# A change to a kernel

A Trainium2 kernel in raw Bass for eight cores. Each change is traced through the code before it is run; then its result is given, and at the end why.

## The inputs

From the reference program:

~~~python
D_MODEL = 1024
BATCH = 8
SEQ = 4096
DEPTH = 1
CHUNK = 64
Q_BLOCK = 128
MIX_WIDTH = D_MODEL
GLA_WIDTH = MIX_WIDTH // 2
DSA_WIDTH = MIX_WIDTH - GLA_WIDTH
GLA_HEADS = 4
GLA_DV = GLA_WIDTH // GLA_HEADS
GLA_DK = GLA_DV // 2
GLA_QK = GLA_HEADS * GLA_DK
GLA_LOWRANK = 16
GLA_TAU = 16.0
DSA_HEADS = 8
DSA_DH = DSA_WIDTH // DSA_HEADS
IDX_HEADS = 8
IDX_DIM = 64
TOPK_MAX = 256
D_FF = 2816
LN_EPS = 1e-5
RMS_EPS = 1e-6
DEEPNORM_ALPHA = (2.0 * DEPTH) ** 0.25
DEEPNORM_BETA = (8.0 * DEPTH) ** -0.25
IN_SPLITS = (GLA_QK, GLA_QK, GLA_WIDTH, GLA_WIDTH, GLA_LOWRANK,
             DSA_WIDTH, DSA_WIDTH, DSA_WIDTH, IDX_HEADS * IDX_DIM, IDX_DIM, IDX_HEADS)
IN_TOTAL = 2 * GLA_QK + 2 * GLA_WIDTH + GLA_LOWRANK + 3 * DSA_WIDTH + IDX_HEADS * IDX_DIM + IDX_DIM + IDX_HEADS
def setup_inputs(seed: int = 0) -> dict:
    key = jax.random.key(seed)
    ks = jax.random.split(key, 17)
    nrm = lambda k, shape, fan_in, gain=1.0: jax.random.normal(k, shape, jnp.float32) * (gain * fan_in ** -0.5)
    return {
        "x": jax.random.normal(ks[0], (BATCH, SEQ, D_MODEL), jnp.float32),
        "w_in": nrm(ks[1], (DEPTH, D_MODEL, IN_TOTAL), D_MODEL),
        "w_gla_a2": nrm(ks[2], (DEPTH, GLA_LOWRANK, GLA_QK), GLA_LOWRANK),
        "b_gla_a": 0.1 * jax.random.normal(ks[3], (DEPTH, GLA_QK), jnp.float32),
        "gla_norm_g": 1.0 + 0.02 * jax.random.normal(ks[4], (DEPTH, GLA_DV), jnp.float32),
        "w_out": nrm(ks[5], (DEPTH, MIX_WIDTH, D_MODEL), MIX_WIDTH, DEEPNORM_BETA),
        "ffn1_w_gu": nrm(ks[6], (DEPTH, D_MODEL, 2 * D_FF), D_MODEL),
        "ffn1_w_down": nrm(ks[7], (DEPTH, D_FF, D_MODEL), D_FF, DEEPNORM_BETA),
        "ffn2_w_gu": nrm(ks[8], (DEPTH, D_MODEL, 2 * D_FF), D_MODEL),
        "ffn2_w_down": nrm(ks[9], (DEPTH, D_FF, D_MODEL), D_FF, DEEPNORM_BETA),
        "ln1_g": 1.0 + 0.02 * jax.random.normal(ks[10], (DEPTH, D_MODEL), jnp.float32),
        "ln1_b": 0.02 * jax.random.normal(ks[11], (DEPTH, D_MODEL), jnp.float32),
        "ln2_g": 1.0 + 0.02 * jax.random.normal(ks[12], (DEPTH, D_MODEL), jnp.float32),
        "ln2_b": 0.02 * jax.random.normal(ks[13], (DEPTH, D_MODEL), jnp.float32),
        "ln3_g": 1.0 + 0.02 * jax.random.normal(ks[14], (DEPTH, D_MODEL), jnp.float32),
        "ln3_b": 0.02 * jax.random.normal(ks[15], (DEPTH, D_MODEL), jnp.float32),
    }
~~~

## The kernel

This version passes the check below. Parts that the changes do not touch are left out, as marked.

~~~python
from contextlib import ExitStack
import numpy as np
import concourse.bass as bass
import concourse.mybir as mybir
from concourse.alu_op_type import AluOpType as ALU
from concourse.bass_utils import run_bass_kernel_spmd
F32 = mybir.dt.float32
BF16 = mybir.dt.bfloat16
AF = mybir.ActivationFunctionType
AX = mybir.AxisListType
D = 1024
DFF = 2816
NFC = 22
SEQ = 4096
NCORES = 8
STK = 512
ALPHA = 2.0 ** 0.25
C_FFN = 0.25 / ALPHA
C_MIX = 1.0 / ALPHA
# ... lines 20 to 28 left out
O_G1, O_D1, O_PJ, O_WO, O_G2, O_D2 = 0, 22, 34, 50, 54, 76
# ... lines 30 to 43 left out
FILLS = [("ik", 7, 1, 0), ("iq0", 1, 1, 0), ("iq1", 2, 0, 1), ("iq2", 0, 1, 0), ("iq3", 7, 0, 1), ("iw", 1, 0, 1),
         ("dq0", 2, 1, 0), ("dq1", 0, 1, 0), ("dq2", 7, 1, 0), ("dq3", 1, 1, 0), ("wt", 2, 0, 1),
         ("dk0", 0, 1, 0), ("dk1", 7, 1, 0), ("dk2", 1, 1, 0), ("dk3", 2, 1, 0),
         ("gq0", 0, 0, 1), ("gq1", 7, 0, 1), ("gk0", 1, 0, 1), ("gk1", 2, 0, 1)]
FILLS += [("gv%d" % t, (0, 7, 1, 2)[t], 1, 0) for t in range(4)]
FILLS += [("kt0", 0, 1, 0), ("kt1", 7, 0, 1)]
# ... lines 50 to 52 left out
CA = [sum(f[2] for f in FILLS[:n + 1]) for n in range(len(FILLS))]
CV = [sum(f[3] for f in FILLS[:n + 1]) for n in range(len(FILLS))]
TA, TV = CA[-1], CV[-1]
CHUNK_OF = {"ga": 0, "ik": 0, "iq": 1, "iw": 3, "dq": 4, "dk": 6, "gq": 8, "gk": 9, "gv": 10, "gg": 12, "dv": 14}
CHUNK_END = ["ik", "iq1", "iq3", "iw", "dq1", "dq3", "dk1", "dk3", "gq1", "gk1", None, "gv3", None, "gg3", None, "dv3"]
def build(T):
    NST = T // STK
# ... lines 60 to 78 left out
    res = sb("res", [128, 4, D], F32)
# ... lines 80 to 87 left out
    gb = sb("gb", [128, 2, D], F32)
# ... lines 89 to 110 left out
    th = [gub[:, 0:512], gub[:, 512:1024]]
# ... lines 112 to 132 left out
    lnvr, lnrs, lnnm = sm(56, 60), sm(60, 64), sm(64, 68)
# ... lines 134 to 138 left out
    psum = es.enter_context(nc.psum_tensor("ps", [128, 4096], F32))
    ps = [psum[:, i * 512:(i + 1) * 512] for i in range(8)]
# ... lines 141 to 155 left out
    a_xT, a_th, a_uc, a_nrm = sem("a_xT"), sem("a_th"), sem("a_uc"), sem("a_nrm")
    a_pj, a_gg, a_gaT, a_dln, a_dE = sem("a_pj"), sem("a_gg"), sem("a_gaT"), sem("a_dln"), sem("a_dE")
# ... lines 158 to 163 left out
    v_sg, v_mask, v_om, v_wo = sem("v_sg"), sem("v_mask"), sem("v_om"), sem("v_wo")
    l_init, l_v, l_ln, l_g, l_gs, l_aT, l_rs, l_gp = (sem("l_init"), sem("l_v"), sem("l_ln"), sem("l_g"), sem("l_gs"), sem("l_aT"),
                                                 sem("l_rs"), sem("l_gp"))
    block = es.enter_context(nc.Block())
    SLOTS = range(-1, NST + 1)
    def has_dsa(s):
        return 0 <= s < NST
    def ffns(s):
        return ([(s - 1, 1)] if s >= 1 else []) + ([(s + 1, 0)] if s + 1 < NST else [])
    FNO, LNO, TRO, LDO, STO = {}, {}, {}, {}, {}
    for s_ in SLOTS:
        if s_ >= 1:
            LNO[s_ - 1, 1] = len(LNO)
            TRO["y", s_ - 1] = len(TRO)
            LDO["h", s_ - 1] = len(LDO)
        for s2, k_ in ffns(s_):
            if k_ == 0:
                TRO["x", s2] = len(TRO)
                LDO["x", s2] = len(LDO)
            FNO[s2, k_] = len(FNO)
            LNO[s2, 2 * k_] = len(LNO)
            if k_ == 0:
                TRO["h", s2] = len(TRO)
    for s_ in SLOTS:
        for s2, k_ in ffns(s_):
            STO["o" if k_ else "h", s2] = len(STO)
    def rows(d, s):
        return d[s * STK:(s + 1) * STK, :].rearrange("(a p) d -> a p d", p=128)
    def n_rel(qb):
        return sum(8 * (q // 4 + 1) for q in range(qb))
    def n_kt(qb):
        return sum(q // 4 + 1 for q in range(qb))
    def n_kb(qb):
        return sum(q + 1 for q in range(qb))
    def n_vp(qb):
        return sum(q // 2 + 1 for q in range(qb))
# ... lines 200 to 213 stand in the diff
        for t in range(-1, 4):
            q = min(left, quota[t + 1] if t < 3 else left)
            if t == 2:
                q = max(0, left - last)
            qb = 4 * s + t
            main = [("y", t, 0, 0)] if t < 0 and s else []
            if t < 3:
                main += [("sel", t + 1, b, 7) for b in range(2 * (s + 1) + 1)]
            if t < 0:
                main += [("gA", t, 0, 10), ("gI", t, 0, 10)] + [("gO", t, i, 6) for i in range(4)] + [("gT", t, 0, 0)]
            else:
                main += [("att", t, u, 5) for u in range(qb + 1)] + [("pv", t, 0, 4)]
            want = sum(m[3] for m in main)
            f = min(1.0, q / want) if t < 3 else 1.0
            done = 0.0
            for kind, tt, i, n in main:
                k = min(int(done + n * f) - int(done), q)
                done += n * f
# ... lines 232 to 237 stand in the diff
                q -= k
                left -= k
            if t >= 0:
                us.append(("om", t, 0, 0))
        while left > 0:
            k = min(8, left)
            us.append(("tail", 4, 0, k))
            left -= k
        return us
    def events(s):
        ev, at = [], 0
        for n, (s2, k) in enumerate(ffns(s)):
            if k == 0:
                ev += [(at + c + 1, "xT", (s2, k), c) for c in range(8)]
                at += MM_XT
            ev += [(at + 16 * fc + 8, "th", (s2, k), fc) for fc in range(NFC)]
            ev += [(at + 16 * fc + 16, "uc", (s2, k), fc) for fc in range(NFC)]
            if k == 1 and len(ffns(s)) > 1:
                ev.append((at + 16 * NFC + 16, "xs", ffns(s)[1], 0))
            for dh in range(2):
# ... lines 258 to 272 stand in the diff
        return out
# ... lines 274 to 282 stand in the diff
            for o in range(34):
                first = 16 * o if o < O_D1 else 352 + (o - O_D1) // 6 * 88 + (o - O_D1) % 6 * 16
                todo.append((at_ + first, ("f", FNO[s2, k_], o, (O_G2 if k_ else O_G1) + o)))
            at_ += MM_FFN
        at_ = 0
        for kind_, t_, u_, n_ in units(s_):
            u_ = u_ - 1 if kind_ == "att" else 4 * s_ + t_
            if kind_ in ("att", "pv") and u_ >= 0 and u_ % 2 == 0:
                LOADS.append(("v", 4 * s_ + t_, u_ // 2, None))
            at_ += n_
            while todo and todo[0][0] < at_:
                LOADS.append(todo.pop(0)[1])
        LOADS += [w_ for _, w_ in todo]
    W = [w_ for w_ in LOADS if w_[0] != "v"]
    FIRST = {}
    for w_ in W:
        FIRST.setdefault(w_[3], len(FIRST))
    CAST = sorted(FIRST, key=lambda c: FIRST[c])
    WPOS = {w_[:3]: j_ for j_, w_ in enumerate(W)}
    VORD = [w_[1:3] for w_ in LOADS if w_[0] == "v"]
    def fill_wait(e, s, n):
        if FILLS[n][2]:
# ... lines 305 to 310 stand in the diff
                return m
        return None
    def chunk_read(e, j):
        kind, n, o, _c = W[j]
        if kind == "f" and o < O_D1:
            e.wait_ge(p_u, n * NFC + o + 1)
        elif kind == "f":
            d = o - O_D1
            if d % 6 == 5:
                e.wait_ge(p_dn, 8 * n + 4 * (d // 6) + 4)
# ... lines 321 to 330 left out
    def _(pe):
# ... lines 332 to 336 left out
        def turned(kind, s):
            tr = TRO[kind, s]
            if kind == "x":
                pe.wait_ge(d_xs, 16 * (s + 1))
            else:
                pe.wait_ge(a_nrm, 4 * (LNO[s, 0 if kind == "h" else 1] + 1))
            for c in range(8):
                if c >= 4:
                    pe.wait_ge(v_xT if c % 2 else a_xT, 4 * tr + (c - 4) // 2 + 1)
                for t4 in range(4):
                    o = ps[c % 4][:, t4 * 128:(t4 + 1) * 128]
                    if kind == "x":
                        ins = pe.matmul(o, xs[:, t4, c * 128:(c + 1) * 128], identb[:], start=t4 == 0, stop=t4 == 3)
                    else:
                        ins = pe.transpose(o, res[:, t4, c * 128:(c + 1) * 128], identf)
                ins.then_inc(p_tr, 1)
                yield
        def ffn(s, k):
            n = FNO[s, k]
            xT = xTs[s % 2]
# ... lines 357 to 359 left out
            for fc in range(NFC):
                f = n * NFC + fc
                wv = weights("f", n, fc).rearrange("p (c f) -> p c f", c=8)
# ... lines 363 to 365 left out
                for c in range(8):
                    ins = pe.matmul(ps[bg], wv[:, c, 0:128], xT[:, c, :], start=c == 0, stop=c == 7)
# ... lines 368 to 372 left out
                for c in range(8):
                    ins = pe.matmul(ps[bu], wv[:, c, 128:256], xT[:, c, :], start=c == 0, stop=c == 7)
# ... lines 375 to 379 left out
            for dh in range(2):
                for g in range(6):
                    wv = weights("f", n, O_D1 + 6 * dh + g).rearrange("p (i f) -> p i f", i=4)
                    for i in range(min(4, NFC - 4 * g)):
# ... lines 384 to 386 left out
                        for t4 in range(4):
                            if dh == 1 and fc == 0:
                                pe.wait_ge(v_res, 8 * n + t4 + 1)
                            ins = pe.matmul(ps[t4], aT[:, fc, t4 * 128:(t4 + 1) * 128], wv[:, i, :],
# ... lines 391 to 396 left out
        def stream(s):
            for s2, k in ffns(s):
                if k == 0:
                    if s2 >= 2:
                        pe.wait_ge(v_res, 8 * FNO[s2 - 2, 1] + 8)
                    yield from turned("x", s2)
                yield from ffn(s2, k)
        def projection(s):
            xT = xTs[s % 2]
# ... lines 406 to 411 left out
            wv = weights("p", s, 0).rearrange("p (c f) -> p c f", c=8)
            for c in range(8):
                ins = pe.matmul(ps[0], wv[:, c, 0:128], xT[:, c, :], start=c == 0, stop=c == 7)
            ins.then_inc(p_ga, 1)
            for n in range(len(FILLS)):
# ... lines 417 to 427 left out
                elif kind == "kt":
                    fill_wait(pe, s, FIX["gk1"])
# ... lines 430 to 435 left out
                elif kind == "iw":
                    wv = weights("p", s, CHUNK_OF[kind]).rearrange("p (c f) -> p c f", c=8)
                    for t4 in range(4):
                        for c in range(8):
                            ins = pe.matmul(ps[bank][:, t4 * 8:t4 * 8 + 8], xT[:, c, t4 * 128:(t4 + 1) * 128],
                                            wv[:, c, 0:8], start=t4 == 0 and c == 0, stop=t4 == 3 and c == 7)
                elif kind in ("gv", "gg", "dv"):
                    if name[2] != "0":
                        continue
                    for i in range(2):
                        wv = weights("p", s, CHUNK_OF[kind] + i).rearrange("p (c f) -> p c f", c=8)
                        for t4 in range(4):
# ... lines 448 to 451 left out
                            for c in range(8):
                                ins = pe.matmul(ps[b4][:, i * 256:(i + 1) * 256], xT[:, c, t4 * 128:(t4 + 1) * 128],
                                                wv[:, c, :], start=i == 0 and c == 0, stop=i == 1 and c == 7)
# ... lines 455 to 459 left out
                else:
                    p = int(name[2]) if len(name) > 2 else 1
                    wv = weights("p", s, CHUNK_OF[kind] + p // 2).rearrange("p (c f) -> p c f", c=8)
                    for c in range(8):
                        ins = pe.matmul(ps[bank], wv[:, c, p % 2 * 128:(p % 2 + 1) * 128], xT[:, c, :],
                                        start=c == 0, stop=c == 7)
                ins.then_inc(p_pj, 1)
                if name == "ik":
                    pe.wait_ge(a_gaT, s + 1)
                    for t4 in range(4):
# ... lines 470 to 475 stand in the diff
                        for t4 in range(4):
                            ins = pe.matmul(ps[5 + p][:, t4 * 128:(t4 + 1) * 128], spt[:, t4, p * 128:(p + 1) * 128],
                                            trin, start=t4 == 0, stop=t4 == 3)
                    ins.then_inc(p_dec, 1)
            for n in range(len(FILLS) - 4, len(FILLS)):
                fill_wait(pe, s, n)
            pe.wait_ge(a_dE, s + 1)
        def gla(s, kind, i):
            if kind == "gA":
                pe.wait_ge(a_acc, n_kt(4 * s + 1))
            for t4 in range(4) if kind != "gO" else (i,):
                gi = 4 * s + t4
                tsl = slice(t4 * 128, (t4 + 1) * 128)
                if kind == "gA":
# ... lines 490 to 493 left out
                elif kind == "gI":
# ... lines 495 to 499 left out
                elif kind == "gO":
# ... lines 501 to 517 left out
        def select(s, t4, b):
            qb = 4 * s + t4
            N = (qb + 1) * 128
            nb = 2 * (s + 1)
# ... lines 522 to 531 left out
            if b < nb:
# ... lines 533 to 590 left out
            qb = 4 * s + t4
            pe.wait_ge(v_om, qb + 1)
            for i in range(4):
                ins = pe.matmul(ps[4][:, i * 128:(i + 1) * 128], omx[:, i * 128:(i + 1) * 128], identb[:],
                                start=i == 0, stop=i == 3)
            ins.then_inc(p_om, 1)
        def wout(s):
            xT = xTs[s % 2]
            pe.wait_ge(a_gT, 4 * s + 4)
            pe.wait_ge(a_omT, 4 * s + 4)
# ... lines 601 to 614 stand in the diff
        pe.wait_ge(d_cf, 16)
        pe.wait_ge(v_id, 1)
# ... lines 617 to 625 stand in the diff
                elif kind == "att":
                    attend(s, t, i)
                elif kind == "pv":
                    pv(s, t, 4 * s + t)
                elif kind == "om":
                    om(s, t)
# ... lines 632 to 646 stand in the diff
            tr = TRO[kind, s]
            act.wait_ge(p_tr, 8 * tr + c + 1)
            dst = xTs[s % 2][:, c, :]
            if kind == "x":
                act.activation(dst, ps[c % 4], AF.Copy).then_inc(a_xT, 1)
            else:
# ... lines 653 to 671 stand in the diff
                act.wait_ge(p_u, f + 1)
                if i >= 2:
                    act.wait_ge(l_aT, f - 1)
                act.activation(uc[i % 2], ps[(1, 3)[i % 2]], AF.Copy).then_inc(a_uc, 1)
# ... lines 676 to 682 stand in the diff
                act.wait_ge(v_mask, 4 * s)
            act.wait_ge(p_ga, s + 1)
            act.activation(gaT, ps[0], AF.Copy).then_inc(a_gaT, 1)
            for n in range(len(FILLS)):
                name, bank, na, _nv = FILLS[n]
                kind = name.rstrip("0123456789")
                pv = ps[bank]
                if kind == "gg":
                    t4 = int(name[2])
                    act.wait_ge(p_pj, s * len(FILLS) + n + 1)
# ... lines 693 to 698 stand in the diff
                if kind == "ik":
                    dst = Kix[:, tok0:tok0 + STK]
                elif kind == "iq":
                    dst, pv = qi[:, :, int(name[2]), :], pv.rearrange("p (g q) -> p g q", g=16)
                elif kind == "dq":
                    dst = qT[:, int(name[2]), :]
                elif kind == "dk":
                    dst = Kc[:, int(name[2]), tok0:tok0 + STK]
                elif kind == "gv":
                    dst = vg[:, int(name[2]), :]
# ... lines 709 to 714 left out
                if name == "iq0":
                    act.wait_ge(v_dadd, s + 1)
                    act.activation(spt, spt, AF.Exp, scale=-1.0).then_inc(a_self, 1)
                    act.wait_ge(a_self, s + 1)
                    act.activation(spt, spt, AF.Ln, bias=one).then_inc(a_dln, 1)
                if name == "dq0":
# ... lines 721 to 725 left out
                    act.activation(E2, cum, AF.Exp, scale=-1.0).then_inc(a_dE, 1)
        def state(s, t4):
# ... lines 728 to 732 left out
            act.activation(Sbt[:, nxt, 0, :], Sst[:, 0, :], AF.Identity, scale=dlast[:, s % 2, 0, t4:t4 + 1])
            act.activation(Sbt[:, nxt, 1, :], Sst[:, 1, :], AF.Identity,
                           scale=dlast[:, s % 2, 1, t4:t4 + 1]).then_inc(a_Sb, 1)
        def gla(s, kind, i):
            if kind == "gI":
                for t4 in range(3):
                    state(s, t4)
            elif kind == "gO":
# ... lines 741 to 748 left out
            elif kind == "gT":
# ... lines 750 to 753 left out
        def select(s, t4, b):
# ... lines 755 to 759 left out
            if b < 2 * (s + 1):
                ncol = min(512, N - b // 2 * 512)
                for g in range(4):
# ... lines 763 to 766 left out
                    act.activation(rhb[:, i % 8, 0:ncol], ps[4 + i % 3][:, 0:ncol], AF.Relu,
                                   scale=wabs[:, t4, r, g:g + 1]).then_inc(a_rel, 1)
# ... lines 769 to 773 left out
        def attend(s, t4, u):
            u0 = n_kb(4 * s + t4)
            act.wait_ge(p_lg, u0 + u + 1)
            if u0 + u >= 2:
                act.wait_ge(p_pv, u0 + u - 1)
            act.activation(PT[:, u % 2, :], psum[:, 4 * 512:6 * 512], AF.Exp, scale=0.125).then_inc(a_exp, 1)
        def om(s, t4):
            act.wait_ge(p_om, 4 * s + t4 + 1)
            act.activation(xTs[s % 2][:, 4:8, t4 * 128:(t4 + 1) * 128], ps[4].rearrange("p (a t) -> p a t", a=4),
                           AF.Copy).then_inc(a_omT, 1)
        act.wait_ge(l_init, 1)
        act.wait_ge(d_cf, 16)
# ... lines 786 to 793 stand in the diff
                elif kind == "att":
                    attend(s, t, i)
                elif kind == "om":
                    om(s, t)
# ... lines 798 to 810 stand in the diff
        def after_own():
            dve.wait_ge(v_self, own[0])
        def mine(ins):
            ins.then_inc(v_self, 1)
            own[0] += 1
        def turned(kind, s, c):
            tr = TRO[kind, s]
            dve.wait_ge(p_tr, 8 * tr + c + 1)
            dst = xTs[s % 2][:, c, :]
            if kind == "x":
                dve.tensor_copy(dst, ps[c % 4]).then_inc(v_xT, 1)
            else:
                k = 0 if kind == "h" else 1
                dve.tensor_scalar(dst, ps[c % 4], lncol[:, k, 0, c:c + 1], lncol[:, k, 1, c:c + 1], ALU.mult,
                                  ALU.add).then_inc(v_xT, 1)
        def statistics(s, k):
            ln = LNO[s, k]
            if ln:
                dve.wait_ge(a_nrm, 4 * ln)
            for t4 in range(4):
                mine(dve.bn_stats(lnst[:, 12 * t4:12 * t4 + 6], res[:, t4, 0:512]))
                mine(dve.bn_stats(lnst[:, 12 * t4 + 6:12 * t4 + 12], res[:, t4, 512:1024]))
            after_own()
            for t4 in range(4):
                mine(dve.bn_aggr(lnmv[:, t4, :], lnst[:, 12 * t4:12 * t4 + 12]))
            after_own()
            dve.tensor_scalar(lnvr, lnmv[:, :, 1], EPS_LN, None, ALU.add).then_inc(v_var, 1)
        def mean_term(s, k):
            ln = LNO[s, k]
            dve.wait_ge(l_rs, ln + 1)
            dve.scalar_tensor_tensor(lnnm, lnmv[:, :, 0], -1.0, lnrs, ALU.mult, ALU.mult).then_inc(v_nmr, 1)
        def event(s, kind, which, i):
            n = FNO[which]
            if kind == "th":
                f = n * NFC + i
                dve.wait_ge(a_th, f + 1)
                dve.scalar_tensor_tensor(th[i % 2], th[i % 2], 1.0, ps[(0, 2)[i % 2]], ALU.add,
                                         ALU.mult).then_inc(v_t, 1)
            elif kind == "ev":
                dh, t4 = i // 4, i % 4
                dve.wait_ge(p_dn, 8 * n + i + 1)
                if dh == 0:
                    if which[1] == 0:
                        dve.wait_ge(d_ld[t4], 16 * (LDO["x", which[0]] + 1))
                    else:
                        dve.wait_ge(l_ln, 4 * LNO[which[0], 1] + t4 + 1)
                r = res[:, t4, dh * 512:(dh + 1) * 512]
                dve.scalar_tensor_tensor(r, ps[t4], C_FFN, r, ALU.mult, ALU.add).then_inc(v_res, 1)
            elif kind == "st":
                dve.wait_ge(v_res, 8 * n + 8)
                statistics(which[0], 2 * which[1])
            elif kind == "nm":
                mean_term(which[0], 2 * which[1])
            elif kind == "xT" and i % 2 == 1:
                turned("x", which[0], i)
        def projection(s):
# ... lines 867 to 869 left out
            for n in range(len(FILLS)):
# ... lines 871 to 876 left out
                if kind == "gq":
                    p = int(name[2])
                    dve.wait_ge(a_dE, s + 1)
                    for hh in range(2):
                        r = slice(hh * 64, (hh + 1) * 64)
                        ins = dve.scalar_tensor_tensor(qgbd[r, p, :, hh * 128:(hh + 1) * 128],
                                                       pv[r, :].rearrange("p (a t) -> p a t", a=4), 0.125,
                                                       E1[r, p, :].rearrange("p (a t) -> p a t", a=4),
                                                       ALU.mult, ALU.mult)
                elif kind == "gk":
                    p = int(name[2])
                    ins = dve.tensor_tensor(kgT[:, p, :], pv, E2[:, p, :], ALU.mult)
# ... lines 889 to 892 left out
                elif kind == "gg":
                    t4 = int(name[2])
                    dve.wait_ge(a_gg, 4 * s + t4 + 1)
                    ins = dve.scalar_tensor_tensor(th[t4 % 2], th[t4 % 2], 1.0, pv, ALU.add, ALU.mult)
                elif kind == "iw":
                    ins = dve.tensor_tensor(
                        wgrp, pv[:, 0:32].rearrange("p (t h) -> p t h", t=4).unsqueeze(3).to_broadcast([128, 4, 8, 4]),
                        grpm.unsqueeze(1).unsqueeze(1).to_broadcast([128, 4, 8, 4]), ALU.mult)
                else:
                    wt = pv[:, 0:128].rearrange("p (t h g) -> p t h g", t=4, h=8)
                    for p in range(4):
                        r = slice(32 * p, 32 * p + 32)
                        mine(dve.tensor_scalar(wsgn[r], wt[r, :, 2 * p:2 * p + 2, :], 0.0, 2.0, ALU.is_ge, ALU.mult))
                    after_own()
                    mine(dve.tensor_scalar(wsgn[:], wsgn[:], -1.0, None, ALU.add))
                    after_own()
                    for p in range(4):
                        r = slice(32 * p, 32 * p + 32)
# ... lines 911 to 916 stand in the diff
                        ALU.mult).then_inc(v_sg, 1)
        def gla(s, kind, i):
            if kind == "gA":
                for t4 in range(4):
                    dve.wait_ge(p_gA, 4 * s + t4 + 1)
                    dve.tensor_tensor(ATt[:, t4, :].rearrange("p (h t) -> p h t", h=4),
                                      ps[4 + t4].rearrange("p (h t) -> p h t", h=4),
                                      cmask.unsqueeze(1).to_broadcast([128, 4, 128]), ALU.mult).then_inc(v_AT, 1)
            elif kind == "gI":
                for t4 in range(4):
# ... lines 927 to 932 left out
                    for p in range(2):
                        for hh in range(2):
                            r = slice(hh * 64, (hh + 1) * 64)
                            ins = dve.scalar_tensor_tensor(Sst[r, p, :], Sst[r, p, :], dlast[r, b, p, tp:tp + 1],
                                                           ps[4 + t4][r, p * 256 + hh * 128:p * 256 + (hh + 1) * 128],
                                                           ALU.mult, ALU.add)
# ... lines 939 to 942 left out
            elif kind == "gO" and i == 3:
                dve.wait_ge(a_sq, 4 * s + 4)
                dve.tensor_scalar(gss, gss, 4.0 / 128.0, 4.0 * RMS_EPS, ALU.mult, ALU.add).then_inc(v_gss, 1)
            elif kind == "gT":
                dve.wait_ge(l_gp, s + 1)
                dve.wait_ge(l_gs, 4 * s + 4)
                for t4 in range(4):
                    for h in range(4):
                        hsl = slice(h * 128, (h + 1) * 128)
                        ins = dve.scalar_tensor_tensor(gsil[:, t4, hsl], ps[4 + t4][:, hsl],
                                                       grs[:, 4 * t4 + h:4 * t4 + h + 1], gsil[:, t4, hsl],
                                                       ALU.mult, ALU.mult)
                    ins.then_inc(v_og, 1)
        def search(s, t4):
# ... lines 957 to 963 left out
            if qb >= 2:
# ... lines 965 to 980 left out
                mine(dve.tensor_scalar(cc, cc, 0.5, None, ALU.mult))
                mine(dve.tensor_scalar(h0, h0, 0.5, None, ALU.mult))
                after_own()
                mine(dve.tensor_scalar(hk, pow2, h0, None, ALU.mult))
                after_own()
                yield 1.5
                for k in range(KIT):
# ... lines 988 to 991 left out
                    mine(dve.scalar_tensor_tensor(cc, pm, hk[:, k:k + 1], cc, ALU.mult, ALU.add))
# ... lines 993 to 999 left out
        def mask(s, t4):
# ... lines 1001 to 1006 left out
            dve.tensor_scalar(mb[:, 0:N], accs[qb % 2][:, 0:N], sm(166, 167) if qb >= 2 else tauc, NEG, ALU.is_lt,
                              ALU.mult).then_inc(v_mask, 1)
        def output(s, t4):
# ... lines 1010 to 1018 left out
            for b in range(2):
                ins = dve.tensor_tensor(omx[:, b * 256:(b + 1) * 256].rearrange("p (h e) -> p h e", e=64),
                                        pv[:, b, :, 0:64], rd[:, b, :].unsqueeze(2).to_broadcast([128, 4, 64]),
                                        ALU.mult)
            ins.then_inc(v_om, 1)
        def wout(s):
            for j in range(4):
                for t4 in range(4):
                    n = 4 * j + t4
                    r = res[:, t4, j * 256:(j + 1) * 256]
# ... lines 1029 to 1037 stand in the diff
            clock, mine_clock = 0.0, 0.0
            steps, found = None, False
# ... lines 1040 to 1046 stand in the diff
                        must and masks <= t or mine_clock < upto and not (must and masks > t)):
                    if found:
                        if free < masks:
                            break
                        mask(s, masks)
                        mine_clock += 2.0
                        masks, found = masks + 1, False
                        continue
                    if steps is None:
                        steps = search(s, masks)
                    c = next(steps, None)
                    if c is None:
                        steps, found = None, True
                    else:
                        mine_clock += c
                if must:
                    clock = max(clock, mine_clock + 1.0)
                if ev or kind[0] in "yg" or kind == "pv":
                    mine_clock = max(mine_clock, clock)
                if kind == "sel" and i == 2 * (s + 1):
                    selected = t
# ... lines 1068 to 1073 stand in the diff
                elif kind == "pv":
                    output(s, t)
                    mine_clock += 1.3
                    free = t + 1
                mine_clock += COST.get(kind, 0.0)
                for e in ev:
                    event(s, *e)
                    mine_clock += COST.get(e[0], 0.0)
                clock = max(clock, mine_clock - 6.0)
        dve.wait_ge(d_cf, 16)
        dve.wait_ge(l_init, 1)
        dve.tensor_copy(identb[:], identf).then_inc(v_id, 1)
# ... lines 1086 to 1100 stand in the diff
        def cast(upto):
            while issued[0] < min(upto, NCH):
                i = issued[0]
                if i >= NCV:
                    pool.wait_ge(d_cv[i % NCV], 16 * (i // NCV))
                pool.dma_start(out=wb_d[CAST[i]], in_=ws_d[CAST[i]],
                               max_dma_last_dim=4096).then_inc(d_cv[i % NCV], 16)
                issued[0] += 1
        def load_gb(ln):
            k = {v: key[1] for key, v in LNO.items()}.get(ln)
# ... lines 1111 to 1114 left out
            for j in range(2):
                pool.dma_start(out=gb[:, j, :], in_=lnp_d[2 * k + j]).then_inc(d_gb, 16)
        def gain_bias(s, k):
            ln = LNO[s, k]
            pool.wait_ge(d_gb, 32 * (ln + 1))
            for t4 in range(4):
                r = res[:, t4, :]
                pool.wait_ge(a_nrm, 4 * ln + t4 + 1)
                if k < 2:
                    pool.wait_ge(p_tr, 8 * TRO["y" if k else "h", s] + 8)
                pool.tensor_tensor(r, r, gb[:, 0, :], ALU.mult).then_inc(l_g, 1)
                pool.wait_ge(l_g, 4 * ln + t4 + 1)
                pool.tensor_tensor(r, r, gb[:, 1, :], ALU.add).then_inc(l_ln, 1)
# ... lines 1128 to 1132 left out
        def rsqrt(s, k):
            pool.wait_ge(v_var, LNO[s, k] + 1)
            pool.tensor_tensor(lnrs, lnvr, mhalf[:, 0:4], ALU.pow).then_inc(l_rs, 1)
# ... lines 1136 to 1138 left out
        def event(s, kind, which, i):
            if kind == "uc":
                f = FNO[which] * NFC + i
                pool.wait_ge(v_t, f + 1)
                pool.wait_ge(a_uc, f + 1)
                if i == 0 and s >= 0:
                    pool.wait_ge(d_vs, 32 * min(s + 1, NST))
                pool.tensor_tensor(aT[:, i, :], th[i % 2], uc[i % 2], ALU.mult).then_inc(l_aT, 1)
# ... lines 1147 to 1150 left out
            elif kind == "xs":
                pool.wait_ge(l_aT, (FNO[which[0] - 2, 1] + 1) * NFC)
                stage_x(which[0])
            elif kind == "rs":
                rsqrt(which[0], 2 * which[1])
            elif kind == "gb" and which[1] == 1:
                gain_bias(which[0], 2)
        stage_x(0)
        cast(NCV)
        pool.memset(Sst[:], 0.0)
        pool.memset(Sbt[:], 0.0)
        pool.memset(dlast, 1.0)
        pool.memset(mhalf, -0.5)
        pool.memset(tauc, -1e29)
        pool.memset(qgbd[:], 0.0).then_inc(l_init, 1)
        load_gb(0)
# ... lines 1167 to 1172 stand in the diff
                                       th[t4 % 2].rearrange("p (h v) -> p h v", h=4),
                                       gn.unsqueeze(1).to_broadcast([128, 4, 128]), ALU.mult).then_inc(l_gs, 1)
                pool.wait_ge(l_v, s + 1)
                pool.wait_ge(a_pj, (s + 1) * TA)
                for a in range(2):
                    pool.dma_start(out=v_d[2 * s + a], in_=vst[:, 2 * a:2 * a + 2, :]).then_inc(d_vs, 16)
# ... lines 1179 to 1186 stand in the diff
                    pool.wait_ge(v_gss, s + 1)
                    pool.tensor_tensor(grs, gss, mhalf, ALU.pow).then_inc(l_gp, 1)
                for ev in evs:
                    event(s, *ev)
            if s + 1 < NST:
                gain_bias(s + 1, 0)
            if s < 0:
                cast(54)
        for t4 in range(4):
            pool.wait_ge(d_st[t4], 16 * len(STO))
    @block.sync
    def _(sp):
        def load_rows(kind, s, stored):
            for t4 in range(4):
                if stored is not None:
                    sp.wait_ge(d_st[t4], 16 * (STO[stored] + 1))
                src = rows(x_d, s)[t4] if kind == "x" else hs_d[s % 2, t4]
                sp.dma_start(out=res[:, t4, :], in_=src).then_inc(d_ld[t4], 16)
        sp.dma_start(out=cf[:], in_=cf_d).then_inc(d_cf, 16)
        load_rows("x", 0, None)
        seen, nv = set(), 0
        for kind, n, o, c in LOADS:
# ... lines 1209 to 1214 left out
                sp.dma_start(out=Vr[:, nv % NVP, :, :], in_=v_d[o]).then_inc(d_v[nv % NVP], 16)
                nv += 1
                continue
            j = WPOS[kind, n, o]
            if j >= RING:
                chunk_read(sp, j - RING)
            if c not in seen:
                sp.wait_ge(d_cv[FIRST[c] % NCV], 16 * (FIRST[c] // NCV + 1))
                seen.add(c)
            sp.dma_start(out=ring[:, j % RING, :], in_=wb_d[c]).then_inc(d_w[j % RING], 16)
# ... lines 1225 to 1233 stand in the diff
def _chunk_cols(w, cols_list):
    out = np.zeros((128, 8, 256), np.float32)
    o = 0
    for cols in cols_list:
        sel = w[:, cols]
        n = sel.shape[1]
        out[:, :, o:o + n] = sel.reshape(8, 128, n).transpose(1, 0, 2)
        o += n
    return out.reshape(128, 2048)
def _build_ws(w_in, w_out, w_gu1, w_d1, w_gu2, w_d2):
# ... lines 1244 to 1292 left out
def _run(inputs, T, trace=False):
# ... lines 1294 to 1306 left out
    nb = x.shape[0]
    in_maps = [{"x": np.ascontiguousarray(x[b, :T]), "ws": ws, "cf": cf, "lnp": lnp} for b in range(nb)]
    res = run_bass_kernel_spmd(nc, in_maps, core_ids=list(range(nb)), trace=trace)
    return res
def kernel(**inputs):
    res = _run(inputs, SEQ)
    out = np.stack([np.asarray(r["out"], np.float32) for r in res.results], 0)
    return out
~~~

## The check

Each version is built for the chip and then run in the instruction-level simulator with its race detector on. The run must end, and the outputs must be finite and agree with the reference within bounds. A version can fail by a data race, a semaphore race, a deadlock, NaN or inf, wrong values, a read of memory that it has not written, or a refusal by the build. The simulator fills memory that was never written with NaN and refuses most reads of bytes that still belong to an earlier tile.

## Change 1, to the kernel above

~~~diff
--- before.py
+++ after.py
@@ -200,14 +200,15 @@
     def units(s):
         total = sum(MM_FFN + (MM_XT if k == 0 else 0) for _, k in ffns(s))
         if not has_dsa(s):
-            return ([("y", 4, 0, 0)] if s >= 1 else []) + [("tail", 4, 0, 8)] * (-(-total // 8))
+            return (([("y", 4, 0, 0)] if s >= 1 else []) + [("tail", 4, 0, 8)] * (-(-total // 8)) +
+                    ([("hT", 4, c, 0) for c in range(8)] if s < 0 else []))
         us, left = [], total
         def slack(t):
             n = (4 * s + t + 2) * 128
             v = 14 * (n * 1.04e-3 + 0.8) + (25 if t < 0 else 10)
             p = 1.75 * (s + 1) + (0.95 * (4 * s + t + 1) if t >= 0 else 10)
             return max(0, (v - p) / 0.23)
-        last = min(left, 5 * max(0, 4 * s - 4)) if s + 1 < NST else min(left, 100)
+        last = min(left, 5 * max(0, 4 * s - (10 if s + 1 < NST else 16)))
         sl = [slack(t) for t in range(-1, 3)]
         extra = (total - last - sum(sl)) / 4
         quota = [int(x + extra) for x in sl] if extra > 0 else [int(x * (total - last) / sum(sl)) for x in sl]
@@ -232,6 +233,8 @@
                 us.append((kind, tt, i, k))
                 q -= k
                 left -= k
+                if kind == "att" and t == 3 and i > qb - 4 and s + 1 < NST:
+                    us += [("hT", t, 2 * (i - qb + 3) + c, 0) for c in range(2)]
             while q > 0:
                 k = min(8, q)
                 us.append(("tail", t, 0, k))
@@ -258,15 +261,18 @@
                 ev += [(at + 352 + 88 * (dh + 1), "ev", (s2, k), 4 * dh + t4) for t4 in range(4)]
             at += MM_FFN
             ev += [(at, "st", (s2, k), 0), (at + 24, "rs", (s2, k), 0), (at + 28, "nm", (s2, k), 0),
-                   (at + 32, "nr", (s2, k), 0), (at + 40, "gb", (s2, k), 0)]
+                   (at + 52, "gb", (s2, k), 0)]
+            ev += [(at + 32 + 5 * t4, "nr", (s2, k), t4) for t4 in range(4)]
         return sorted(ev, key=lambda e: e[0])
     def due(s):
         us, ev = units(s), events(s)
         out, at, j = [], 0, 0
+        total = sum(u[3] for u in us)
         for i, u in enumerate(us):
-            at += u[3]
+            at += 5 if u[0] == "att" and at >= total else u[3]
+            end = i == len(us) - 1 or us[i + 1][:1] + us[i + 1][2:] == ("hT", 0, 0)
             here = []
-            while j < len(ev) and (ev[j][0] <= at or i == len(us) - 1):
+            while j < len(ev) and (ev[j][0] <= at or end):
                 here.append(ev[j][1:])
                 j += 1
             out.append(here)
@@ -274,9 +280,11 @@
     LOADS = []
     for s_ in SLOTS:
         if has_dsa(s_):
-            LOADS += [("p", s_, o, O_PJ + o) for o in range(16)]
+            LOADS += [("p", s_, o, O_PJ + o) for o in range(10)]
         if s_ >= 1:
             LOADS += [("w", s_ - 1, o, O_WO + o) for o in range(4)]
+        if has_dsa(s_):
+            LOADS += [("p", s_, o, O_PJ + o) for o in range(10, 16)]
         todo, at_ = [], 0
         for s2, k_ in ffns(s_):
             at_ += MM_XT if k_ == 0 else 0
@@ -305,6 +313,8 @@
             e.wait_ge(a_pj, s * TA + CA[n])
         if FILLS[n][3]:
             e.wait_ge(v_pj, s * TV + CV[n])
+    def banks_wo(s):
+        return range(3, 7) if s < NST - 1 else range(8)
     def fill_before(n):
         for m in range(n - 1, -1, -1):
             if FILLS[m][1] == FILLS[n][1]:
@@ -470,6 +480,9 @@
                         ins = pe.matmul(ps[3 + t4 // 2][:, t4 % 2 * 256:(t4 % 2 + 1) * 256],
                                         gaT[:, t4 * 128:(t4 + 1) * 128], wa2p, start=t4 % 2 == 0, stop=t4 % 2 == 1)
                     ins.then_inc(p_gate, 1)
+                if name == "gk1" and s:
+                    pe.wait_ge(a_dE, s + 1)
+                    wout(s - 1)
                 if name == "dq0":
                     pe.wait_ge(a_dln, s + 1)
                     for p in range(2):
@@ -601,14 +614,15 @@
             pe.wait_ge(v_om, 4 * s + 4)
             if s == NST - 1 and s >= 1:
                 pe.wait_ge(v_res, 8 * FNO[s - 1, 1] + 8)
+            nb = len(banks_wo(s))
             for j in range(4):
                 wv = weights("w", s, j).rearrange("p (c f) -> p c f", c=8)
                 for t4 in range(4):
                     n = 4 * j + t4
-                    if n >= 8:
-                        pe.wait_ge(v_wo, 16 * s + n - 7)
+                    if n >= nb:
+                        pe.wait_ge(v_wo, 16 * s + n - nb + 1)
                     for c in range(8):
-                        ins = pe.matmul(ps[n % 8][:, 0:256], xT[:, c, t4 * 128:(t4 + 1) * 128], wv[:, c, :],
+                        ins = pe.matmul(ps[banks_wo(s)[n % nb]][:, 0:256], xT[:, c, t4 * 128:(t4 + 1) * 128], wv[:, c, :],
                                         start=c == 0, stop=c == 7)
                     ins.then_inc(p_wo, 1)
             pe.wait_ge(v_wo, 16 * s + 16)
@@ -617,9 +631,10 @@
         for s in SLOTS:
             if has_dsa(s):
                 projection(s)
-            if s >= 1:
+            elif s == NST:
                 wout(s - 1)
             feed = stream(s)
+            rows_h = turned("h", s + 1) if s + 1 < NST else None
             for kind, t, i, n in units(s):
                 if kind == "sel":
                     select(s, t, i)
@@ -632,15 +647,12 @@
                 elif kind == "y":
                     for _ in turned("y", s - 1):
                         pass
+                elif kind == "hT":
+                    next(rows_h, None)
                 elif kind != "tail":
                     gla(s, kind, i)
                 for _ in range(n):
                     next(feed, None)
-            for _ in feed:
-                pass
-            if s + 1 < NST:
-                for _ in turned("h", s + 1):
-                    pass
     @block.scalar
     def _(act):
         def turned(kind, s, c):
@@ -653,19 +665,19 @@
                 k = 0 if kind == "h" else 1
                 act.activation(dst, ps[c % 4], AF.Identity, scale=lncol[:, k, 0, c:c + 1],
                                bias=lncol[:, k, 1, c:c + 1]).then_inc(a_xT, 1)
-        def normalise(s, k):
+        def normalise(s, k, t4):
             ln = LNO[s, k]
             act.wait_ge(v_nmr, ln + 1)
-            for t4 in range(4):
-                r = res[:, t4, :]
-                act.activation(r, r, AF.Identity, scale=lnrs[:, t4:t4 + 1],
-                               bias=lnnm[:, t4:t4 + 1]).then_inc(a_nrm, 1)
+            r = res[:, t4, :]
+            act.activation(r, r, AF.Identity, scale=lnrs[:, t4:t4 + 1], bias=lnnm[:, t4:t4 + 1]).then_inc(a_nrm, 1)
         def event(s, kind, which, i):
             if kind == "th":
                 f = FNO[which] * NFC + i
                 act.wait_ge(p_g, f + 1)
                 if i >= 2:
                     act.wait_ge(l_aT, f - 1)
+                elif s >= 0:
+                    act.wait_ge(l_gs, 4 * min(s + 1, NST))
                 act.activation(th[i % 2], ps[(0, 2)[i % 2]], AF.Tanh, scale=0.5).then_inc(a_th, 1)
             elif kind == "uc":
                 f = FNO[which] * NFC + i
@@ -676,7 +688,7 @@
             elif kind == "xT" and i % 2 == 0:
                 turned("x", which[0], i)
             elif kind == "nr":
-                normalise(which[0], 2 * which[1])
+                normalise(which[0], 2 * which[1], i)
         def projection(s):
             tok0 = s * STK
             if s:
@@ -693,6 +705,9 @@
                     if t4 >= 2:
                         act.wait_ge(l_gs, 4 * s + t4 - 1)
                     act.activation(th[t4 % 2], pv, AF.Tanh, scale=0.5).then_inc(a_gg, 1)
+                if name == "gg3" and s:
+                    for t4 in range(4):
+                        normalise(s - 1, 1, t4)
                 if not na:
                     continue
                 act.wait_ge(p_pj, s * len(FILLS) + n + 1)
@@ -786,8 +801,9 @@
         for s in SLOTS:
             if has_dsa(s):
                 projection(s)
-            if s >= 1:
-                normalise(s - 1, 1)
+            if s == NST:
+                for t4 in range(4):
+                    normalise(s - 1, 1, t4)
             for (kind, t, i, _n), evs in zip(units(s), due(s)):
                 if kind == "sel":
                     select(s, t, i)
@@ -798,13 +814,13 @@
                 elif kind == "y":
                     for c in range(0, 8, 2):
                         turned("y", s - 1, c)
+                elif kind == "hT":
+                    if i % 2 == 0:
+                        turned("h", s + 1, i)
                 elif kind[0] == "g":
                     gla(s, kind, i)
                 for ev in evs:
                     event(s, *ev)
-            if s + 1 < NST:
-                for c in range(0, 8, 2):
-                    turned("h", s + 1, c)
     @block.vector
     def _(dve):
         own = [0]
@@ -911,6 +927,12 @@
                         ins = dve.scalar_tensor_tensor(wabs[r], wt[r, :, 2 * p:2 * p + 2, :], C_IDX, wsgn[r],
                                                        ALU.mult, ALU.mult)
                 ins.then_inc(v_pj, 1)
+                if name == "gk1" and s:
+                    wout(s - 1)
+                    dve.wait_ge(v_wo, 16 * s)
+                    statistics(s - 1, 1)
+                if name == "kt1" and s:
+                    mean_term(s - 1, 1)
                 if kind == "wt":
                     dve.tensor_tensor(Ssg[:], wsgn[:].rearrange("p t r g -> p (t r g)").unsqueeze(2).to_broadcast(
                         [128, 32, 32]), selm[:, 0:32].unsqueeze(1).to_broadcast([128, 32, 32]),
@@ -1029,9 +1051,10 @@
                     dve.wait_ge(p_wo, 16 * s + n + 1)
                     if j == 0:
                         dve.wait_ge(d_ld[t4], 16 * (LDO["h", s] + 1))
-                    dve.scalar_tensor_tensor(r, ps[n % 8][:, 0:256], C_MIX, r, ALU.mult,
+                    dve.scalar_tensor_tensor(r, ps[banks_wo(s)[n % len(banks_wo(s))]][:, 0:256], C_MIX, r, ALU.mult,
                                              ALU.add).then_inc(v_wo, 1)
-        COST = {"th": 0.7, "ev": 0.7, "st": 7.5, "nm": 0.3, "xT": 0.35, "gA": 6.0, "gI": 4.5, "gO": 0.3, "gT": 4.5, "y": 3.0}
+        COST = {"th": 0.7, "ev": 0.7, "st": 7.5, "nm": 0.3, "xT": 0.35, "gA": 6.0, "gI": 4.5, "gO": 0.3, "gT": 4.5, "y": 3.0,
+                "hT": 0.4}
         def dsa(s):
             us, evs = units(s), due(s)
             selected, free, masks = -1, -1, 0
@@ -1040,7 +1063,7 @@
             for (kind, t, i, n), ev in zip(us, evs):
                 must = kind == "att" and i == 0
                 start = clock
-                clock += {"sel": max(0.9 + 0.23 * n, 2.6), "att": max(1.2 + 0.23 * n, 1.95), "y": 8.0}.get(
+                clock += {"sel": max(0.9 + 0.23 * n, 2.6), "att": max(1.2 + 0.23 * n, 1.95), "y": 8.0, "hT": 1.0}.get(
                     kind, 0.23 * n + (1.0 if kind[0] == "g" else 0.0))
                 upto = start if kind[0] in "yg" else clock
                 while has_dsa(s) and masks < 4 and selected >= masks and (
@@ -1068,6 +1091,9 @@
                 elif kind == "y":
                     for c in range(1, 8, 2):
                         turned("y", s - 1, c)
+                elif kind == "hT":
+                    if i % 2 == 1:
+                        turned("h", s + 1, i)
                 elif kind[0] == "g":
                     gla(s, kind, i)
                     free = 0 if kind == "gT" else free
@@ -1086,15 +1112,12 @@
         for s in SLOTS:
             if has_dsa(s):
                 projection(s)
-            if s >= 1:
+            if s == NST:
                 wout(s - 1)
                 dve.wait_ge(v_wo, 16 * s)
                 statistics(s - 1, 1)
                 mean_term(s - 1, 1)
             dsa(s)
-            if s + 1 < NST:
-                for c in range(1, 8, 2):
-                    turned("h", s + 1, c)
     @block.gpsimd
     def _(pool):
         issued = [0]
@@ -1167,6 +1190,8 @@
         for s in SLOTS:
             if has_dsa(s):
                 pool.memset(vst[:, :, :].rearrange("p t (h e) -> p t h e", e=65)[:, :, :, 64:65], 1.0).then_inc(l_v, 1)
+                if s:
+                    rsqrt(s - 1, 1)
                 for t4 in range(4):
                     pool.wait_ge(v_pj, s * TV + CV[FIX["gg%d" % t4]])
                     pool.tensor_tensor(gsil[:, t4, :].rearrange("p (h v) -> p h v", h=4),
@@ -1179,8 +1204,9 @@
                 if s == 0 and NST > 1:
                     pool.wait_ge(l_gs, 4)
                     stage_x(1)
+            if s == NST:
+                rsqrt(s - 1, 1)
             if s >= 1:
-                rsqrt(s - 1, 1)
                 gain_bias(s - 1, 1)
             for (kind, t, i, _n), evs in zip(units(s), due(s)):
                 if kind == "gO" and i == 3:
@@ -1225,9 +1251,9 @@
             for s in range(1, NST):
                 if (kind, n, o) == ("f", FNO[s, 0], 12):
                     load_rows("x", s, ("h", 0) if s == 1 else ("o", s - 2))
-            if kind == "p" and n >= 1 and o == 8:
-                load_rows("h", n - 1, ("h", n))
-            if (kind, n, o) == ("w", NST - 1, 0):
+            if kind == "w" and n < NST - 1 and o == 0:
+                load_rows("h", n, ("h", n + 1))
+            if (kind, n, o) == ("w", NST - 1, 2):
                 load_rows("h", NST - 1, ("o", NST - 2) if NST > 1 else ("h", 0))
     es.close()
     return nc
~~~

### Trace

1. The hunks, in order.
 - `units`: appends `("hT", 4, c, 0)` for s<0, changes `last`, and inserts two `hT` units after each of the last four t=3 `att`.
 - `events`/`due`: `nr` split by t4, `gb` at +52, 5 added per spent `att`, flush before the first `hT`.
 - `LOADS`: `w` chunks between `p` 9 and 10.
 - `banks_wo`: banks 3..6, or 0..7 for the last tile.
 - PE: `wout(s-1)` after `gk1`, `rows_h` fed by `hT`, final drains gone.
 - ACT: `normalise` per t4, new `l_gs` wait for `th`, `normalise(s-1,1,·)` at `gg3`.
 - DVE: `wout` and `statistics` at `gk1`, `mean_term` at `kt1`, odd `hT`.
 - Pool: `rsqrt(s-1,1)` ahead of the gg loop. SP: the h row load moves to chunk `w` 0, or `w` 2 for the last tile.

2. Is the FFN feed exhausted without `for _ in feed: pass`? In `units`, t=2 takes `left - last` and the tail loop empties its q, so t=3 starts with at most `last`. At s=7 `last` is at most 60: 32 `att` units of 5 use it in 12. At s=5 it is at most 50: `att` 0..9 use it, and the first `hT` follows `att` i=qb-3=20. At s=0 it is 0. Slot -1 has ceil(total/8) tails of 8. Each `turned` step increments before its yield; the end of `ffn` (lines 391 to 396) is left out. By the units' counts the whole stream is issued before `hT`.

3. Do the eight `hT` steps carry the right index? s=0: qb=3, i=0..3, `2 * (i - qb + 3) + c` gives 0..7. s=6: qb=27, i=24..27 gives 0..7. `turned` yields eight times. ACT takes even c, DVE odd c, as `a_xT` and `v_xT` require, so the counts per TRO stay at 4 each.

4. Can the transposes start before the statistics chain? `end` compares `us[i+1][:1] + us[i+1][2:]` with `("hT", 0, 0)`, true for `("hT", 3, 0, 0)` and `("hT", 4, 0, 0)`. All of st, rs, nm, nr0..3 are therefore emitted at or before that unit. At s=0 rs, nm and nr0..3 land in `att` 0: ACT does its exp, then waits `v_nmr`; DVE waits `l_rs`; Pool waits `v_var`; none needs a later PE instruction. For s=5, eleven spent `att` units give total+55, past +52. PE waits `a_nrm >= 4*(ln+1)`, so no cycle.

5. Does `hT` collide in PSUM during attention? It writes `ps[c % 4]`, banks 0..3. The exp reads banks 4 and 5, `om` uses 4, and `sel` units for t+1 stop at t<3. The last FFN reads of banks 0..3 precede `a_nrm` through `v_res` and `v_nmr`. The c>=4 waits free each bank before reuse.
 The destination `xTs[(s+1)%2]` was last read by FFN(s+1,0), behind the same chain, while `om` writes `xTs[s%2]`.

6. With `hT` now before the last `om`, who protects bank 4 from the next gate matmuls into `ps[3 + t4 // 2]`? They wait `a_gaT >= s+1`. ACT copies `gaT` after its `om` read in program order, and the Trainium skill's PSUM page states ScalarE's queue is strict FIFO. `om` waits `v_om`, which covers the DVE reads of pv. Closed by `a_gaT`.

7. Are banks 3..6 free for `wout(s-1)` at `gk1`? Visible fills up to `gk1` use 0, 1, 2, 7. Banks 3, 4 hold the gate sums, read before `v_dadd`; banks 5, 6 hold `cum`. ACT waits `v_dadd` before `a_dln`, then finishes E2 with `a_dE`; PE waits `a_dE >= s+1`.
 Counts for s=1 (argument 0): n=3 no wait; n=4 waits v_wo>=1; n=15 waits v_wo>=12; the end waits 16. DVE reads `banks_wo(s)[n % 4]`, the same index. Later gv/gg/dv matmuls follow the `v_wo` wait on PE.

8. Are res and xT right for the moved `wout`? It reads `xTs[(s-1)%2]`, complete by `a_gT`, `a_omT`; projection(s) reads the other buffer. DVE waits `d_ld[t4]` for ("h", s-1), whose DMA waits `d_st` for ("h", s). Pool stores that at the end of slot s-1, after `p_tr` shows all eight transposes. So the reload cannot overtake PE's reads of res. `y` overwrites `xTs[(s-1)%2]` only after PE leaves `wout`.

9. Does the new order lock? Pool: memset vst, `rsqrt` waits `v_var`. DVE: `gk1`, wout, `statistics`, needing PE, the load and the prior normalise (`a_nrm`); `kt1` waits `l_rs`. ACT at `gg3` waits `v_nmr`. Pool's gg loop comes after `rsqrt`. Had `rsqrt` stayed behind `a_pj >= (s+1)*TA`, any ACT fills after `gg3` would close a cycle; ahead of the gg loop, there is none. The `gg` FILLS entries are left out, but CHUNK_END places gg after gv, consistent with `kt1` preceding `gg3`.

10. Do loads follow PE's order? PE reads p 0..9, w 0..3, p 10..15, which is the new LOADS order. CAST order is unchanged, since every p is first met in slot 0 and w in slot 1. At `("w", NST-1, 2)` SP waits the store of "o" 6, issued in slot 7: 20 spent `att` units give +100 past total, beyond +52. Eight-bank `wout` issues n=0..7 on chunks 0 and 1 first. For s>=2 the x load at FFN chunk 12 needs the previous `gb` at +52, before matmul +200. No cycle.

11. What did the old late `normalise` order incidentally? ACT then followed Pool's gg reads of `th` through `l_rs`. The new `act.wait_ge(l_gs, 4 * min(s + 1, NST))` restores this for i<2; later i wait `l_aT`. At s=8 the value is 32, reached in slot 7. Buffer aliases on left-out lines for `uc` cannot be checked; slot 0 of the passing code had no such late chain either.

12. Are the statistics buffers safe? `statistics` waits `a_nrm >= 4*ln`, so the prior normalise finished with lnrs and lnnm; `v_wo >= 16*s` orders DVE's own residual writes before bn_stats. `nr` t4 gives four increments per ln as before, and `gb` at +52 follows +47.

13. No fault emerged. The riskiest access is the early `wout` into banks 3..6, closed by `pe.wait_ge(a_dE, s + 1)` and the `v_wo` counts; next is `th` reuse, closed by `l_gs`. The forecast is a pass, with residual doubt over left-out lines and aliases.

Verdict before the run: it passes the check (chance of passing: 79 in 100).

### Result

The version passed the check. It also gave the right result on a Trainium2 chip.

## Why change 1 passed

A near version failed with a data race:

~~~text
RaceCondition: Single-core race (core 0)
WRITE(sb_gub) without proper synchronization with prior op READ(sb_gub) which is Pool instruction #189, but this WRITE is only synchronized with Pool instructions through #188.
Prior Instruction I-49199 :  PL TensorTensor out=[dt.bfloat16@sb_gsil_set+1024:[[2048, 128], [1, 512]]] in=[dt.float32@sb_gub_set:[[2048, 128], [1, 512]], dt.float32@sb_cf_set+896:[[1220, 128], [0, 4], [1, 128]]] op=AluOpType.mult  update:S[l_gs]++1
Current Instruction I-34038 : ACT Activation out=[dt.float32@sb_gub_set:[[2048, 128], [1, 512]]] in=[dt.float32@ps_set:[[4096, 128], [1, 512]], 0, 0.5, 0] func=ActivationFunctionType.Tanh  update:S[a_th]++1
~~~

From that version to this one:

~~~diff
--- before.py
+++ after.py
@@ -677,4 +677,6 @@
                 if i >= 2:
                     act.wait_ge(l_aT, f - 1)
+                elif s >= 0:
+                    act.wait_ge(l_gs, 4 * min(s + 1, NST))
                 act.activation(th[i % 2], ps[(0, 2)[i % 2]], AF.Tanh, scale=0.5).then_inc(a_th, 1)
             elif kind == "uc":
~~~

The place that could most easily have broken is `th`, which is `gub[:, 0:512]` and `gub[:, 512:1024]`. In `projection`, ACT writes it for `gg`, DVE updates it in place, and Pool reads it into `gsil` with `.then_inc(l_gs, 1)`. The next slot event of kind "th" writes it again.

The old ACT code ran all of `normalise(s - 1, 1)` after `projection(s)`. Its `v_nmr` wait led through `l_rs` to Pool's `rsqrt`, which stood after the gg loop, so ACT was ordered behind the gg reads in slots with a previous tile. The change moves `rsqrt(s-1,1)` ahead of that loop and `normalise` to `gg3`, so that order goes.

The near version shows the loss. ACT's Tanh, scale 0.5, writes `sb_gub` from column 0. Pool's TensorTensor `I-49199` reads the same columns into `sb_gsil` at offset 1024, which is t4=2, and would increment `l_gs`; ACT is ordered only through Pool instruction 188, that read being 189.

The two added lines make the Tanh of i=0 and i=1 wait `l_gs >= 4*min(s+1, NST)`: all four gg reads. For i>=2, `l_aT` follows. The rule is the race detector's, from the message: the write needs a semaphore path from that read, from a later Pool compute instruction or from an explicit Pool drain after it, and the path it had reached only through #188.

The trace in hindsight. The forecast was right. Step 11 decided it: it names the order that the old `normalise` gave by way of `l_rs`, and `act.wait_ge(l_gs, 4 * min(s + 1, NST))` as its replacement; the near version confirms both.

Step 11's "slot 0 of the passing code had no such late chain either" is right as to `normalise`; there the printed lines show another order: Pool runs `pool.wait_ge(l_gs, 4)` before `stage_x(1)`, and PE waits `d_xs` in `turned("x", 1)` before the FFN matmuls that the Tanh waits for. The body of `stage_x`, which must increment `d_xs`, is left out.

The recounts hold: 60 and 12 units at s=7, 50 and `att` 20 at s=5, `hT` indices 0 to 7, `v_wo` 1 and 12, 32 at s=8. 

Step 2 (end of `ffn`), step 9 (the `gg` entries of FILLS) and step 11 (aliases of `uc`) rested on left-out lines; the pass settles them for the simulator.

To carry over. When a change moves a wait or the instruction it leads to, list every buffer reuse that the old wait ordered indirectly through another engine's program order, and find for each a semaphore path from that reader or from a later compute instruction of its engine.
